# A change to a kernel

A Trainium2 kernel in raw Bass. Each change is traced through the code before it is run; then its result is given, and at the end why.

## The inputs

From the reference program:

~~~python
D_MODEL = 2048
BATCH = 1
SEQ = 256
DEPTH = 1
DEC_BATCH = 8
DEC_SEQ = 1
PAST_LEN = 2048
PAGE_SIZE = 128
CONV_WIDTH = D_MODEL // 2
RET_WIDTH = D_MODEL - CONV_WIDTH
RET_HEADS = 8
RET_HEAD_DIM = RET_WIDTH // RET_HEADS
CONV_K = 3
RET_CHUNK = 128
ROPE_BASE = 10000.0
IN_WIDTH = 3 * CONV_WIDTH + 4 * RET_WIDTH
PEER_HEADS = 8
PEER_NKEYS = 128
PEER_N = PEER_NKEYS * PEER_NKEYS
PEER_QDIM = 256
PEER_HALF = PEER_QDIM // 2
PEER_TOPK = 16
PEER_TOKEN_BLOCK = 128
EPS = 1e-6
GN_EPS = 1e-5
kernel_name = "hymba_conv_retention_peer_step"
_drawn_inputs = setup_inputs
def setup_inputs(seed: int = 0) -> dict:
    key = jax.random.key(seed)
    ks = jax.random.split(key, 16)
    f32 = jnp.float32
    nrm = lambda k, s, sc: jax.random.normal(k, s, f32) * sc
    return {
        'x_prompt': nrm(ks[0], (BATCH, SEQ, D_MODEL), 1.0),
        'x_sample': nrm(ks[1], (DEC_BATCH, DEC_SEQ, D_MODEL), 1.0),
        'state_conv': nrm(ks[2], (DEPTH, DEC_BATCH, CONV_K - 1, CONV_WIDTH), 1.0),
        'state_ret': nrm(ks[3], (DEPTH, DEC_BATCH, RET_HEADS, RET_HEAD_DIM, RET_HEAD_DIM), 1.0),
        'norm_mix_g': 1.0 + nrm(ks[4], (DEPTH, D_MODEL), 0.02),
        'w_in': nrm(ks[5], (DEPTH, D_MODEL, IN_WIDTH), D_MODEL ** -0.5),
        'conv_w': nrm(ks[6], (DEPTH, CONV_K, CONV_WIDTH), CONV_K ** -0.5),
        'ret_gn_g': 1.0 + nrm(ks[7], (DEPTH, RET_WIDTH), 0.02),
        'ret_gn_b': nrm(ks[8], (DEPTH, RET_WIDTH), 0.02),
        'w_out': nrm(ks[9], (DEPTH, D_MODEL, D_MODEL), D_MODEL ** -0.5),
        'norm_ffn_g': 1.0 + nrm(ks[10], (DEPTH, D_MODEL), 0.02),
        'peer_w_q': nrm(ks[11], (DEPTH, D_MODEL, PEER_HEADS * PEER_QDIM), D_MODEL ** -0.5),
        'peer_sub_keys': nrm(ks[12], (DEPTH, PEER_HEADS, 2, PEER_NKEYS, PEER_HALF), PEER_HALF ** -0.5),
        'peer_u': nrm(ks[13], (DEPTH, PEER_N, D_MODEL), D_MODEL ** -0.5),
        'peer_v': nrm(ks[14], (DEPTH, PEER_N, D_MODEL), PEER_HEADS ** -0.5),
        'norm_final_g': 1.0 + nrm(ks[15], (D_MODEL,), 0.02),
    }
def setup_inputs(seed=0):
    import zlib
    import numpy as np
    out = dict(_drawn_inputs(seed))
    spreads = {}
    factors = {'ret_gn_g': 11.877, 'ret_gn_b': 12.096, 'norm_final_g': 20.664, 'norm_ffn_g': 12.939}
    for name, (base, spread) in spreads.items():
        noise = np.random.default_rng([zlib.crc32(name.encode()), seed]).standard_normal(out[name].shape)
        drawn = base * np.exp(spread * noise) if base else spread * noise
        out[name] = __import__('jax').numpy.asarray(drawn.astype(out[name].dtype))
    for name, factor in factors.items():
        out[name] = (out[name] * factor).astype(out[name].dtype)
    return out
~~~

## The kernel

This version passes the check below. Parts that the changes do not touch are left out, as marked.

~~~python
from contextlib import ExitStack, contextmanager
import numpy as np
import concourse.bass as bass
from concourse import mybir
F32 = mybir.dt.float32
F32R = mybir.dt.float32r
U32 = mybir.dt.uint32
BF16 = mybir.dt.bfloat16
ALU = mybir.AluOpType
ACT = mybir.ActivationFunctionType
AX = mybir.AxisListType
P = 128
D = 2048
NPROMPT, NSAMPLE = 256, 8
T = NPROMPT + NSAMPLE
CH = D // P
HEADS = 8
HD = 128
PAST = 2048
NK, TOPK = 128, 16
SETS = 2 * HEADS
PICKS = HEADS * TOPK
EPS, GN_EPS = 1e-6, 1e-5
HALF = 8
HCOLS = HALF * P
RING = 4
BANKS = 4
SQ_RING = 4
GROUP = 8
GROUPS = NK // GROUP
SPAN = 64
GB = 8
BATCHES = T // GB
STAGED = 3
BLOCKS = BATCHES // STAGED
# ... lines 36 to 41 left out
T_HEADS, T_CONV, T_OUT, T_Q = 4 * HEADS, 3 * HEADS, CH, SETS
W_CONV = T_HEADS
W_OUT = W_CONV + T_CONV
# ... lines 45 to 54 left out
FREED_U0 = (T_HEADS + T_CONV) // BANKS
# ... lines 56 to 83 left out
TOK = ((0, 128), (128, 128), (256, 8))
# ... lines 85 to 87 left out
CONSTS = {}
# ... lines 89 to 98 left out
def shape_constants():
# ... lines 100 to 107 left out
    half = HD // 2
# ... lines 109 to 129 left out
class Chain:
    def __init__(self, eng, sem):
        self.eng, self.sem, self.base, self.k = eng, sem, 0, 0
    def did(self, ins):
        ins.then_inc(self.sem, 1)
        self.k += 1
    def wait(self):
        self.eng.wait_ge(self.sem, self.base + self.k)
    @contextmanager
    def fori(self, lo, hi, per):
        base, k = self.base, self.k
        with self.eng.Fori(lo, hi) as i:
# ... lines 142 to 145 left out
def build(nc, halves, xT, conv_state, ret_state, norm_mix, conv_w, gn_g, gn_b, norm_ffn, keysT, norm_fin,
          consts, out_yT, out_conv, out_pret, out_sret):
    with ExitStack() as ctx:
        def sb(name, shape, dt=F32, scope=ctx):
            return scope.enter_context(nc.sbuf_tensor(name, shape, dt))
        def sem(name):
            return ctx.enter_context(nc.semaphore(name))
        raw = sb("raw", [P, RING, HALF, P])
        whi = sb("whi", [P, RING, HALF, P], F32R)
        wlo = sb("wlo", [P, RING, HALF, P], F32R)
        xhi = sb("xhi", [P, CH, T], F32R)
        xlo = sb("xlo", [P, CH, T], F32R)
        acc = sb("acc", [P, CH, T])
        keep = sb("keep", [P, KEEP])
        gains = sb("gains", [P, 3, CH])
        stats = sb("stats", [P, 3, T])
        meansq, rstd, newton = stats[:, 0], stats[:, 1], stats[:, 2]
        total = newton
        i1T = sb("i1T", [P, T, 2], BF16)
        i2T = sb("i2T", [P, T, 2], BF16)
        gate_parts = stats[:].rearrange("p a t -> p (a t)").bitcast(BF16)\
            .rearrange("p (n t d) -> p n t d", n=PARTS, d=2)
# ... lines 168 to 176 stand in the diff
        qT = sb("qT", [P, T], F32, mix)
        swapped = sb("swapped", [P, T], F32, mix)
        rot = sb("rot", [P, T], F32, mix)
        v_tok = sb("v_tok", [P, 2, P], F32, mix)
        k_tok = sb("k_tok", [P, 2, P], F32, mix)
        vs_tok = sb("vs_tok", [NSAMPLE, P], F32, mix)
        ks_tok = sb("ks_tok", [NSAMPLE, P], F32, mix)
        v_diag = sb("v_diag", [NSAMPLE, NSAMPLE, P], F32, mix)
        scored = sb("scored", [P, 2, P], F32, mix)
        qx = sb("qx", [P, P], F32, mix)
        state1 = sb("state1", [P, P], F32, mix)
        state2 = sb("state2", [P, P], F32, mix)
        s_old = sb("s_old", [P, NSAMPLE, P], F32, mix)
        s_new = sb("s_new", [P, NSAMPLE, P], F32, mix)
        oT = sb("oT", [P, T], F32, mix)
        dev = sb("dev", [P, T], F32, mix)
        gnorm = sb("gnorm", [P, T], F32, mix)
        silu = sb("silu", [P, T], F32, mix)
        gn = sb("gn", [P, 2, HEADS], F32, mix)
        cw = sb("cw", [P, HEADS, 3], F32, mix)
        hcs = sb("hcs", [P, T], F32, mix)
        up = sb("up", [P, 2 + NPROMPT], F32, mix)
        us = sb("us", [P, 3, NSAMPLE], F32, mix)
        sconv = sb("sconv", [P, HEADS, 2, NSAMPLE], F32, mix)
        conv_out = sb("conv_out", [P, HEADS, 2 + 2 * NSAMPLE], F32, mix)
        yv = sb("yv", [P, T], F32, mix)
# ... lines 203 to 233 left out
        sc = carve(2, 2, NK)
# ... lines 235 to 275 left out
        bank = [ctx.enter_context(nc.psum_tensor(f"bank{b}", [P, 512], F32)) for b in range(8)]
        ones, ident, iota = (keep[:, CONSTS[n][0]:sum(CONSTS[n])] for n in ("ones", "ident", "iota"))
# ... lines 278 to 281 left out
        hi_done = sem("hi_done")
        lo_done = sem("lo_done")
        half_used = sem("half_used")
        bank_free = [sem(f"bank_free{b}") for b in range(BANKS)]
        keep_in = sem("keep_in")
        consts_in = sem("consts_in")
# ... lines 288 to 293 stand in the diff
        sq_ready = sem("sq_ready")
        sq_used = sem("sq_used")
        sq_summed = sem("sq_summed")
        sum_done = sem("sum_done")
        ms_ready = sem("ms_ready")
        root_ready = sem("root_ready")
        norm_ready = sem("norm_ready")
# ... lines 301 to 316 left out
        y_ready = sem("y_ready")
        x1_ready = sem("x1_ready")
        q_ready = sem("q_ready")
        sc_done = sem("sc_done")
        sc_ready = sem("sc_ready")
# ... lines 322 to 356 left out
        def wait_gates(eng, half):
            for i in range(2):
                eng.wait_ge(gates_stored[i], 16 * stored_of((half + 1) * BLOCKS, i))
# ... lines 360 to 365 left out
        def v_tile(g):
            last = isinstance(g, int) and g == GROUPS - 1
            return W_MAIN + g * TILES_ROUND + (0 if last else GROUP)
        @block.sync
        def _(sp):
            def x_block(c):
                sp.dma_start(acc[:, 4 * c:4 * c + 4, :], xT[:, 4 * c:4 * c + 4, :]).then_inc(x_in[c], 16)
            def first_half(s):
                sp.dma_start(raw[:, s], halves[s]).then_inc(raw_full[s], 16)
            sp.dma_start(gains[:, 0, :], norm_mix).then_inc(gain_in, 16)
# ... lines 376 to 406 left out
            for b in range(CH // 2):
                sp.wait_ge(y_out, b + 1)
                sp.dma_start(out_yT[:, 2 * b:2 * b + 2, :], acc[:, 2 * b:2 * b + 2, :]).then_inc(stored, 16)
# ... lines 410 to 413 left out
        def _(pool):
            pool.wait_ge(x_in[3], 16)
            pool.dma_start(tables[:], consts[:, KEEP:NCONST]).then_inc(consts_in, 16)
            for i, g in ((1, norm_ffn), (2, norm_fin)):
                pool.dma_start(gains[:, i, :], g).then_inc(consts_in, 16)
# ... lines 419 to 434 left out
            pool.wait_ge(y_ready, 2 * HEADS)
# ... lines 436 to 441 left out
            pool.wait_ge(sc_ready, SETS)
            for h in range(HEADS):
                pool.dma_start(packed[h * NSAMPLE:(h + 1) * NSAMPLE], samp[0:NSAMPLE, h]).then_inc(packed_in, 16)
            pool.wait_ge(packed_done, 1)
            for h in range(HEADS):
                rows = slice(h * NSAMPLE, (h + 1) * NSAMPLE)
                pool.dma_start(picks[0:NSAMPLE, :, 2, h], pkpicks[rows]).then_inc(unpacked_in, 16)
            def store_gates(b):
                half, i = b // BLOCKS, stage_of(b)
# ... lines 451 to 462 left out
        def _(act):
            def hi_half(r, off):
                s = off % RING
                act.wait_ge(raw_full[s], 16 * (r + off // RING + 1))
                if not (isinstance(r, int) and RING * r + off < RING):
                    act.wait_ge(half_used, RING * r + off - (RING - 1))
                nc.scalar.copy(whi[:, s], raw[:, s]).then_inc(hi_done, 1)
            def ahead(r, k):
                hi_half(r, 2 * k + 2)
                hi_half(r, 2 * k + 3)
            def tile_done(r, k):
                act.wait_ge(half_used, RING * r + 2 * k + 2)
            def squares_of(c, n, src):
                if not (isinstance(n, int) and n < CH + 2):
                    act.wait_ge(sq_used, n - 1)
                nc.scalar.activation(pair[:, c % 2], src, ACT.Square).then_inc(sq_ready, 1)
            def root(n):
                act.wait_ge(ms_ready, n)
                nc.scalar.activation(rstd, meansq, ACT.Abs_reciprocal_sqrt).then_inc(root_ready, 1)
            def load_root(n):
                nc.scalar.activation(warm[:, n + 1:n + 2], warm[:, 0:1], ACT.Abs_reciprocal_sqrt)
# ... lines 484 to 497 stand in the diff
                    hi_half(0, 1)
            def first_squares():
                hi_half(0, 2)
                hi_half(0, 3)
                for c in range(CH):
                    if c >= SQ_RING:
                        act.wait_ge(sq_used, c - SQ_RING + 1)
                    nc.scalar.activation(squares[:, c % SQ_RING], acc[:, c, :], ACT.Square).then_inc(sq_ready, 1)
                    if c == HALF - 1:
# ... lines 507 to 509 left out
                root(1)
                ahead(0, 3)
            def head(h):
                r, first = h * 2, isinstance(h, int) and h == 0
                tiles, att, norm = steps_of(h)
                if first:
                    first_squares()
                elif tiles:
                    ahead(r, 0)
                if att:
                    act.wait_ge(turned, h)
                    nc.scalar.copy(v_tok[:], bank[4][:, 0:2 * P].rearrange("p (c e) -> p c e", c=2))
                    nc.scalar.copy(vs_tok[:], bank[4][0:NSAMPLE, 2 * P:3 * P]).then_inc(tok_ready, 1)
# ... lines 523 to 526 left out
                if att:
                    act.wait_ge(st_done, h)
                    nc.scalar.copy(state1[:], bank[7][:, 0:P]).then_inc(s1_ready, 1)
                if tiles:
# ... lines 531 to 534 left out
                    if not first:
                        ahead(r, 2)
                if att:
                    act.wait_ge(o_done, h)
                    nc.scalar.copy(oT[:], bank[6][:, 0:T]).then_inc(o_ready, 1)
                    act.wait_ge(bank_free[3], h)
                    nc.scalar.activation(silu[:], silu[:], ACT.Silu).then_inc(silu_done, 1)
                if tiles:
                    tile_done(r, 2)
                    act.wait_ge(rot_ready, h * 2 + 1)
                    swap(2)
                    if not first:
                        ahead(r, 3)
# ... lines 548 to 552 left out
            with act.Fori(2, HEADS) as h:
                head(h)
            for h in range(HEADS, HEADS + 2):
                head(h)
            load_root(1)
            r0 = W_CONV // 2
            with act.Fori(0, HEADS // 4) as i:
                for j in range(4):
                    for n in range(3):
# ... lines 562 to 593 stand in the diff
            scores_out(SETS - 1, (SETS - 1) % 2)
            def gelu_out(r, k, g):
                tile_done(r, k)
                b = k % BANKS
                nc.scalar.activation(hid[:, slot_of(g, k)], bank[b][:, 0:T].unsqueeze(1), ACT.Gelu)\
                    .then_inc(bank_free[b], 1)
            def stage_out(n):
                act.wait_ge(gb_used, n + 1)
                b, t0 = n // STAGED, n % STAGED * GB
                i = stage_of(b)
                if t0 == 0 and stored_of(b, i):
                    act.wait_ge(gates_stored[i], 16 * stored_of(b, i))
                nc.scalar.copy(stages[i][:, :, t0:t0 + GB], bank[4 + n % 2][:].rearrange("p (t a) -> p a t", t=GB))\
# ... lines 607 to 610 left out
            for n in range(LEAD_TILES):
                r, k = C_LEAD // 2, n
                ahead(r, k)
                if n == EXP_AT:
                    act.wait_ge(gate_shift, 1)
                    nc.scalar.activation(pexp[:, 0:2], pshift[:, 0:2], ACT.Exp)
                    nc.scalar.activation(pexp[0:NSAMPLE, 2], pshift[0:NSAMPLE, 2], ACT.Exp).then_inc(gate_exp, 1)
# ... lines 618 to 624 left out
            def weigh_hi(g, j, freed, buf):
                for k in (2 * j, 2 * j + 1):
# ... lines 627 to 629 left out
                    nc.scalar.copy(expanded(buf)[0][:, k:k + 1], hid[:, slot_of(g, k)]).then_inc(wh_ready, 1)
# ... lines 631 to 657 left out
            for c in range(CH):
                if c % 2 == 0 and c // 2 < GROUP - 1:
                    ahead(r, c // 2)
                act.wait_ge(bank_free[c % BANKS],
# ... lines 662 to 667 left out
        def _(pe):
            def half(r, off, out, mh, ml, start, stop, waits=()):
                s = off % RING
                pe.wait_ge(lo_done, RING * r + off + 1)
                for c in range(HALF):
                    for sem_, need in (waits[c] if c in waits else ()):
                        pe.wait_ge(sem_, need)
                    nc.tensor.matmul(out, whi[:, s, c], mh[c], start=start and c == 0, stop=False)
                    nc.tensor.matmul(out, whi[:, s, c], ml[c], start=False, stop=False)
                    mm = nc.tensor.matmul(out, wlo[:, s, c], mh[c], start=False, stop=stop and c == HALF - 1)
                mm.then_inc(half_used, 1)
            def out_free(o4, off):
                if o4 is None or isinstance(o4, int) and BANKS * o4 + off < BANKS:
                    return
                pe.wait_ge(bank_free[off % BANKS], o4 + off // BANKS)
            def tile(r, k, o4, off, hi_, lo_, waits=({}, {}), between=None):
                out_free(o4, off)
                b = bank[off % BANKS][:, 0:T]
                half(r, 2 * k, b, [hi_[:, c, :] for c in range(HALF)], [lo_[:, c, :] for c in range(HALF)],
                     True, False, waits[0])
                if between:
                    between()
                half(r, 2 * k + 1, b, [hi_[:, HALF + c, :] for c in range(HALF)],
                     [lo_[:, HALF + c, :] for c in range(HALF)], False, True, waits[1])
            def sum_over_partitions(n):
                if n == 1:
                    pe.wait_ge(keep_in, 16)
                    pe.wait_ge(sq_used, CH)
                else:
                    pe.wait_ge(sq_used, n * CH)
                nc.tensor.matmul(bank[7][:, 0:T], ones, total, start=True, stop=True).then_inc(sum_done, 1)
            def norm_waits(base):
                return tuple({c: [(norm_ready, base + (s * HALF + c) // 2 + 1)] for c in range(0, HALF, 2)}
                             for s in range(2))
            def turn(p):
# ... lines 703 to 710 left out
                for t in range(2):
                    mm = nc.tensor.matmul(bank[6][:, t * P:(t + 1) * P], kT[:, t * P:(t + 1) * P],
                                          qT[:, t * P:(t + 1) * P], start=True, stop=True)
                mm.then_inc(turned, 1)
            def states(p):
# ... lines 716 to 721 left out
                for t in range(2):
                    mm = nc.tensor.matmul(bank[4 + t][:], ks_tok[:], v_diag[:, 4 * t:4 * t + 4, :],
                                          start=True, stop=True)
                mm.then_inc(st_done, 1)
            def outputs(p):
# ... lines 727 to 731 left out
                for b in range(NSAMPLE):
                    mm = nc.tensor.matmul(bank[6][:, NPROMPT + b:NPROMPT + b + 1], s_new[:, b],
                                          qT[:, NPROMPT + b:NPROMPT + b + 1], start=True, stop=True)
                mm.then_inc(o_done, 1)
# ... lines 736 to 739 left out
                pe.wait_ge(dsq_ready, p + 1)
                nc.tensor.matmul(bank[7][:, 0:T], ones, gnorm[:], start=True, stop=True).then_inc(var_done, 1)
            def head(h):
                r, first = h * 2, isinstance(h, int) and h == 0
                tiles, att, _ = steps_of(h)
                for k, part in enumerate((turn, states, outputs, mean)):
# ... lines 746 to 752 stand in the diff
            for h in range(2):
                head(h)
            with pe.Fori(2, HEADS) as h:
                head(h)
# ... lines 757 to 763 stand in the diff
                    w = ({}, {})
                    if first and k == 0:
# ... lines 766 to 776 stand in the diff
                    pe.wait_ge(sc_ready, j - 1)
                for t, (t0, n) in enumerate(TOK):
                    mm = nc.tensor.matmul(bank[4 + b][0:n, t * NK:(t + 1) * NK], qs[:, b, t0:t0 + n],
                                          keys_sb[:, j, :], start=True, stop=True)
                mm.then_inc(sc_done, 1)
            def query_tiles(i):
                first = isinstance(i, int) and i == 0
                for k in range(4):
                    w = norm_waits(CH // 2) if first and k == 0 else ({}, {})
                    if first:
                        pe.wait_ge(x1_ready, CH - BANKS + k + 1)
                    else:
# ... lines 789 to 802 stand in the diff
            score(SETS - 1, (SETS - 1) % 2)
            def batch(n, e):
                pe.wait_ge(gb_ready, n + 1)
                if not (isinstance(n, int) and n < 2):
                    pe.wait_ge(gb_out, n - 1)
                for t in range(GB):
                    o = bank[4 + e][:, t * SPAN:(t + 1) * SPAN]
                    for part in range(PARTS):
                        mm = nc.tensor.matmul(o, onehot2[:, e, t], gated1[:, e, part, t],
                                              start=part == 0, stop=part == PARTS - 1)
                mm.then_inc(gb_used, 1)
            for k in range(GROUP):
                if k < BANKS:
# ... lines 816 to 823 stand in the diff
                tile(C_LEAD // 2 + g * (GROUP // 2), k, FREED_U0 + g * (GROUP // BANKS), k, xhi, xlo)
            with pe.Fori(1, TURN_AT // GROUP) as g:
                for k in range(GROUP):
                    lead_tile(g, k)
            for n in range(TURN_AT // GROUP * GROUP, TURN_AT):
                lead_tile(n // GROUP, n % GROUP)
            pe.wait_ge(picks_ready, 1)
            for b, src in ((4, pick1), (5, pick2), (6, pgate)):
                for t, (t0, n) in enumerate(TOK):
                    flat = src[:, t].rearrange("p h k -> p (h k)")
                    mm = nc.tensor.transpose(bank[b][:, t0:t0 + n], flat[0:n], ident[0:n, 0:n])
            mm.then_inc(picks_turned, 1)
# ... lines 836 to 839 left out
            def v_tiles(r, k0, o4, off0, g, buf, hook):
                w_hi, w_lo = expanded(buf)
                for k in range(GROUP):
                    for s in range(2):
# ... lines 844 to 846 left out
                        half(r, 2 * (k0 + k) + s, bank[off % BANKS][:, 0:T], [w_hi[:, c] for c in range(GROUP)],
# ... lines 848 to 866 left out
            sum_over_partitions(3)
        @block.vector
        def _(dve):
# ... lines 870 to 872 left out
            def lo_half(r, off):
                s = off % RING
                dve.wait_ge(hi_done, RING * r + off + 1)
                v.tensor_tensor(wlo[:, s], raw[:, s], whi[:, s].bitcast(F32), ALU.subtract).then_inc(lo_done, 1)
            def ahead(r, k):
                lo_half(r, 2 * k + 2)
                lo_half(r, 2 * k + 3)
            def tile_done(r, k):
                dve.wait_ge(half_used, RING * r + 2 * k + 2)
            def mean_square(scale, eps, src, need):
                for s_, n_ in need:
                    dve.wait_ge(s_, n_)
                v.tensor_scalar(meansq, src, scale, eps, ALU.mult, ALU.add).then_inc(ms_ready, 1)
            def reciprocal_root(n, out=rstd):
                dve.wait_ge(root_ready, n)
                ch.did(v.tensor_tensor(newton, rstd, rstd, ALU.mult))
                ch.wait()
                ch.did(v.tensor_tensor(newton, newton, meansq, ALU.mult))
                ch.wait()
                ch.did(v.tensor_scalar(newton, newton, -0.5, 1.5, ALU.mult, ALU.add))
# ... lines 893 to 918 stand in the diff
                    lo_half(0, 1)
            def add_square(c, n, of):
                dve.wait_ge(sq_ready, n + 1)
                if c == 0:
                    v.tensor_copy(total, of).then_inc(sq_used, 1)
                else:
                    dve.wait_ge(sq_used, n)
                    v.tensor_tensor(total, total, of, ALU.add).then_inc(sq_used, 1)
            def first_norm():
                for c in range(CH):
                    add_square(c, c, squares[:, c % SQ_RING])
                    if c == HALF - 1:
# ... lines 931 to 933 left out
                mean_square(1.0 / D, EPS, bank[7][:, 0:T], [(sum_done, 1)])
                lo_half(0, 7)
                reciprocal_root(1, rx[:])
# ... lines 937 to 939 left out
                ch.did(v.tensor_tensor(four, four, rx[:].unsqueeze(1).to_broadcast([P, 4, T]), ALU.mult))
                ch.wait()
            def rotate(dst, b, cos, sin, n):
                dve.wait_ge(swap_ready, n + 1)
                if not (isinstance(n, int) and n == 0):
                    dve.wait_ge(rot_ready, n)
                v.tensor_tensor(dst[:], bank[b][:, 0:T], table(cos), ALU.mult).then_inc(bank_free[b], 1)
                ch.did(v.tensor_tensor(rot[:], swapped[:], table(sin), ALU.mult))
                ch.wait()
                v.tensor_tensor(dst[:], dst[:], rot[:], ALU.add).then_inc(rot_ready, 1)
            def of_head(name, p, n=1):
                return table(name)[:, bass.ds(p * n, n)]
            def attention_in(p):
# ... lines 953 to 960 left out
                v.tensor_tensor(v_diag[:], vs_tok[:].unsqueeze(1).to_broadcast([NSAMPLE, NSAMPLE, P]),
                                table("diag")[0:NSAMPLE].unsqueeze(2).to_broadcast([NSAMPLE, NSAMPLE, P]),
                                ALU.mult).then_inc(att_ready, 1)
            def new_states(p):
# ... lines 965 to 971 left out
                for t in range(2):
                    last = v.scalar_tensor_tensor(
# ... lines 974 to 976 left out
                last.then_inc(snew_ready, 1)
            def deviation(p):
                dve.wait_ge(o_ready, p + 1)
                dve.wait_ge(mean_done, p + 1)
                v.scalar_tensor_tensor(out=dev[:], in0=bank[7][:, 0:T], scalar=-1.0 / HD, in1=oT[:],
                                       op0=ALU.mult, op1=ALU.add).then_inc(dev_ready, 1)
            def normed(p):
                reciprocal_root(p + 2)
                if not (isinstance(p, int) and p == 0):
                    dve.wait_ge(y_ready, p)
                ch.did(v.tensor_tensor(yv[:], dev[:], rstd, ALU.mult))
                ch.wait()
                ch.did(v.tensor_scalar(yv[:], yv[:], gn[:, 0, bass.ds(p, 1)], gn[:, 1, bass.ds(p, 1)],
                                       ALU.mult, ALU.add))
                ch.wait()
# ... lines 992 to 994 left out
            def values_out(r):
                tile_done(r, 0)
                v.tensor_tensor(vT[:], bank[0][:, 0:T], rx[:], ALU.mult).then_inc(bank_free[0], 1)
            def gates_out(p):
                dve.wait_ge(half_used, RING * (p * 2) + 2 * BANKS)
                v.tensor_tensor(silu[:], bank[3][:, 0:T], rx[:], ALU.mult).then_inc(bank_free[3], 1)
            def head(h):
                r, first = h * 2, isinstance(h, int) and h == 0
# ... lines 1003 to 1012 left out
                if tiles and not first:
                    values_out(r)
                    ahead(r, 1)
# ... lines 1016 to 1021 left out
                if tiles:
                    if not first:
                        ahead(r, 2)
                    tile_done(r, 1)
                    rotate(kT, 1, "cosk", "sink", h * 2)
                    if not first:
                        ahead(r, 3)
                if att:
                    dve.wait_ge(o_done, h)
                if tiles:
                    tile_done(r, 2)
                    rotate(qT, 2, "cosq", "sinq", h * 2 + 1)
                    if first:
                        ahead(r, 3)
                        ch.did(v.tensor_tensor(rx2[:], rx[:], rx[:], ALU.mult))
                if att:
# ... lines 1038 to 1047 stand in the diff
                head(h)
            for h in range(HEADS, HEADS + 2):
                head(h)
            ch.did(v.memset(up[:, 0:2], 0.0))
            with ch.fori(0, HEADS // 4, 4 * 8) as i:
                r, o4 = W_CONV // 2 + i * 6, W_CONV // BANKS + i * 3
                for j in range(4):
                    c = i * 4 + j
                    sel = bass.ds(c, 1)
                    ahead(r, 3 * j)
                    dve.wait_ge(y_ready, HEADS + c)
                    ch.did(v.tensor_copy(us[:, 0:2, :], sconv[:, sel].rearrange("p c a b -> p (c a) b")))
                    ahead(r, 3 * j + 1)
                    bh, bc, bb = ((3 * j + n) % BANKS for n in range(3))
                    tile_done(r, 3 * j)
                    v.tensor_tensor(hcs[:], bank[bh][:, 0:T], rx2[:], ALU.mult).then_inc(bank_free[bh], 1)
                    tile_done(r, 3 * j + 1)
                    dve.wait_ge(bank_free[bh], o4 + (3 * j) // BANKS + 1)
                    ch.did(v.tensor_tensor(us[:, 2, :], bank[bc][:, NPROMPT:T], hcs[:, NPROMPT:T], ALU.mult))
                    v.tensor_tensor(up[:, 2:], bank[bc][:, 0:NPROMPT], hcs[:, 0:NPROMPT], ALU.mult)\
                        .then_inc(bank_free[bc], 1)
                    dve.wait_ge(bank_free[bc], o4 + (3 * j + 1) // BANKS + 1)
                    ch.wait()
# ... lines 1071 to 1074 left out
                    v.tensor_scalar(yv[:, 0:NPROMPT], up[:, 0:NPROMPT], taps[0], None, ALU.mult)
                    ch.did(v.tensor_scalar(yv[:, NPROMPT:], us[:, 0, :], taps[0], None, ALU.mult))
                    for n in range(1, 3):
                        ch.wait()
                        v.scalar_tensor_tensor(out=yv[:, 0:NPROMPT], in0=up[:, n:n + NPROMPT], scalar=taps[n],
                                               in1=yv[:, 0:NPROMPT], op0=ALU.mult, op1=ALU.add)
                        ch.did(v.scalar_tensor_tensor(out=yv[:, NPROMPT:], in0=us[:, n, :], scalar=taps[n],
                                                      in1=yv[:, NPROMPT:], op0=ALU.mult, op1=ALU.add))
                    ahead(r, 3 * j + 2)
                    tile_done(r, 3 * j + 2)
                    ch.wait()
                    v.tensor_tensor(yv[:], yv[:], bank[bb][:, 0:T], ALU.mult).then_inc(bank_free[bb], 1)
# ... lines 1087 to 1110 stand in the diff
            paced = [2 * C_LEAD + 2]
            def pace():
                n = paced[0]
                if n < 2 * (C_LEAD + BATCH_AT - 1) + 2:
                    lo_half(n // RING, n % RING)
                    paced[0] = n + 1
            def no_step():
                pass
            def top16(vals, idx, src, tmp, step=no_step):
                every = range(len(src))
                for t in every:
                    last = v.max(vals[t][:, 0:8], src[t])
                ch.did(last)
                hold()
                for t in every:
                    v.max_index(idx[t][:, 0:8], vals[t][:, 0:8], src[t])
                    last = v.match_replace(tmp[t], vals[t][:, 0:8], src[t], -3.0e38)
                ch.did(last)
                step()
                hold()
                for t in every:
                    last = v.max(vals[t][:, 8:16], tmp[t])
                ch.did(last)
                hold()
                for t in every:
                    last = v.max_index(idx[t][:, 8:16], vals[t][:, 8:16], tmp[t])
                return last
            def top_set(j, b, k, step=no_step):
                dve.wait_ge(sc_ready, j + 1)
                if not (isinstance(j, int) and j == 0):
                    dve.wait_ge(top_done, j)
                ch.wait()
                v.memset(idle, 0.0)
                top16([best4[:, t, k] for t in range(2)], [idx4[:, t, k] for t in range(2)],
                      [sc[:, b, t] for t in range(2)], [sc2[:, t] for t in range(2)], step).then_inc(top_done, 1)
            def keep_sets(i):
                dve.wait_ge(top_done, i * 4 + 4)
                heads = bass.ds(i * 2, 2)
                for t in range(2):
                    b4 = best4[:, t].rearrange("p (h c) k -> p h c k", c=2)
                    i4 = idx4[:, t].rearrange("p (h c) k -> p h c k", c=2)
                    v.tensor_copy(sval[:, t, heads], b4)
                    last = v.tensor_copy(sidx[:, t, heads], i4)
                ch.did(last)
            def query_tiles(i):
# ... lines 1156 to 1168 stand in the diff
            ch.wait()
            pace()
            def sums(out, lists, middle):
                first, second = lists
                at = 0
                for a0, na, nb in RECTS:
# ... lines 1175 to 1179 left out
                    last = v.tensor_tensor(o, first[place + (slice(a0, a0 + na),)].unsqueeze(k + 1).to_broadcast(shape),
                                           second[place + (slice(0, nb),)].unsqueeze(k).to_broadcast(shape), ALU.add)
                    at += na * nb
                return last
            def compare(n, m, with_, op):
                shape = [n, m * TOPK, TOPK // 2, 2]
                return v.tensor_tensor(marks[0:n, 0:m * TOPK * TOPK].rearrange("p (q a d) -> p q a d", a=TOPK // 2, d=2),
                                       twin[0:n, 0:m * TOPK].unsqueeze(2).to_broadcast(shape),
                                       with_[0:n].rearrange("p (a d) -> p a d", d=2).unsqueeze(1).to_broadcast(shape),
                                       op)
            def marked_sum(out, n, m, values, step):
                def view(x):
                    return x[0:n, 0:m * TOPK * TOPK].rearrange("p (m k a) -> p m k a", k=TOPK, a=TOPK)
                ch.did(v.tensor_tensor(view(marked), view(marks), values.to_broadcast([n, m, TOPK, TOPK]), ALU.mult))
                step()
                ch.wait()
                ch.did(v.tensor_reduce(out, view(marked), AX.X, ALU.add))
                ch.wait()
            def decode(n, m, places, ids1, ids2, out1, out2, step=no_step):
# ... lines 1199 to 1206 left out
                ch.wait()
                ch.did(compare(n, m, rows16[:, 0], ALU.is_ge))
                ch.wait()
# ... lines 1210 to 1213 left out
                ch.wait()
                ch.did(compare(n, m, iota16[:, 0:TOPK], ALU.is_equal))
                ch.wait()
# ... lines 1217 to 1220 left out
            for t in range(2):
                last = sums(cand[:, t], (sval[:, t, :, 0], sval[:, t, :, 1]), [P, HEADS])
            ch.did(last)
            def route(h):
                sel = slice(h, h + 1)
                ch.wait()
# ... lines 1227 to 1230 left out
                ch.wait()
# ... lines 1232 to 1239 left out
            last = top16([pkval[0:n, c] for c in range(2)], [pkidx[0:n, c] for c in range(2)],
                         [packed[0:n, c] for c in range(2)], [packed2[0:n, c] for c in range(2)], pace)
            ch.did(last)
            ch.wait()
# ... lines 1244 to 1249 left out
            ch.wait()
            ch.did(v.tensor_copy(pkplaces[0:n, 0], pkpos[0:n]))
            ch.wait()
# ... lines 1253 to 1259 left out
            ch.wait()
            dve.wait_ge(unpacked_in, 16 * HEADS)
            for n, t in ROWS:
                nt = t.stop - t.start
                last = v.tensor_tensor(pshift[0:n, t], pickv[0:n, t],
                                       pickv[0:n, t, :, 0:1].to_broadcast([n, nt, HEADS, TOPK]), ALU.subtract)
            last.then_inc(gate_shift, 1)
# ... lines 1267 to 1277 left out
            for n, t in ROWS:
                last = v.tensor_reduce(ptotal[0:n, t], pexp[0:n, t], AX.X, ALU.add)
            ch.did(last)
            ch.wait()
            for n, t in ROWS:
                last = v.reciprocal(precip[0:n, t], ptotal[0:n, t])
            ch.did(last)
            ch.wait()
            for n, t in ROWS:
                nt = t.stop - t.start
                last = v.tensor_tensor(pgate[0:n, t], pexp[0:n, t],
                                       precip[0:n, t].unsqueeze(3).to_broadcast([n, nt, HEADS, TOPK]), ALU.mult)
            last.then_inc(picks_ready, 1)
# ... lines 1291 to 1298 left out
            ch.wait()
            ch.did(v.tensor_tensor(gate_rest[:, 0], bank[6][:, 0:T], gate_parts[:, 0, :, 0], ALU.subtract))
            ch.wait()
            ch.did(v.tensor_copy(gate_parts[:, 1], twice(gate_rest[:, 0])))
            ch.wait()
            ch.did(v.tensor_tensor(gate_parts[:, 2], twice(gate_rest[:, 0]), gate_parts[:, 1], ALU.subtract))
            ch.wait()
            def batch_in(n):
                half, b, e = n // BATCHES, n % BATCHES, n % 2
# ... lines 1308 to 1318 left out
                ch.wait()
                shape = [P, GB, SPAN // 2, 2]
                for part in range(PARTS):
                    last = v.tensor_tensor(gated1[:, e, part].rearrange("p t (a d) -> p t a d", d=2),
# ... lines 1323 to 1325 left out
                last.then_inc(gb_ready, 1)
# ... lines 1327 to 1335 left out
            def weigh(g, j, buf):
                if j < QUAD:
                    for k in (2 * j, 2 * j + 1):
# ... lines 1339 to 1344 left out
                        v.tensor_tensor(one, one, here[:, k // QUAD, :, k % QUAD], ALU.mult).then_inc(gt_ready, 1)
                if 0 < j <= QUAD:
                    hi, lo = expanded(buf)
                    for k in (2 * j - 2, 2 * j - 1):
                        dve.wait_ge(wh_ready, g * GROUP + k + 1)
                        v.tensor_tensor(lo[:, k:k + 1], hid[:, slot_of(g, k)], hi[:, k:k + 1].bitcast(F32),
                                        ALU.subtract).then_inc(w_ready, 1)
            def add_out(r, k, off, j):
                dve.wait_ge(half_used, RING * r + 2 * k + j % 2 + 1)
                v.tensor_tensor(acc[:, j, :], bank[off % BANKS][:, 0:T], acc[:, j, :], ALU.add)\
                    .then_inc(bank_free[off % BANKS], 1)
# ... lines 1356 to 1403 left out
            for b in range(CH // 2):
                two = acc[:, 2 * b:2 * b + 2, :]
                v.tensor_tensor(two, two, rstd.unsqueeze(1).to_broadcast([P, 2, T]), ALU.mult).then_inc(y_out, 1)
# ... lines 1407 to 1465 left out
~~~

## The check

Each version is built for the chip and then run in the instruction-level simulator with its race detector on. The run must end, and the outputs must be finite and agree with the reference within bounds. A version can fail by a data race, a semaphore race, a deadlock, NaN or inf, wrong values, a read of memory that it has not written, or a refusal by the build. The simulator fills memory that was never written with NaN and refuses most reads of bytes that still belong to an earlier tile.

## Change 1, to the kernel above

~~~diff
--- before.py
+++ after.py
@@ -168,9 +168,10 @@
         iota16 = sb("iota16", [P, NK], BF16)
         pair = sb("pair", [P, 2, T])
         warm = sb("warm", [P, 4])
+        r_tok = sb("r_tok", [P, 3])
         mix = ExitStack()
-        yhi = sb("yhi", [P, 2 * HEADS, T], F32R, mix)
-        ylo = sb("ylo", [P, 2 * HEADS, T], F32R, mix)
+        xghi = sb("xghi", [P, CH, T], F32R, mix)
+        xglo = sb("xglo", [P, CH, T], F32R, mix)
         tables = sb("tables", [P, NCONST - KEEP], F32, mix)
         vT = sb("vT", [P, T], F32, mix)
         kT = sb("kT", [P, T], F32, mix)
@@ -288,6 +289,10 @@
         gain_in = sem("gain_in")
         warm_set = sem("warm_set")
         xh_ready = sem("xh_ready")
+        x2_ready = sem("x2_ready")
+        x2h_ready = sem("x2h_ready")
+        r_turned = sem("r_turned")
+        r_tok_ready = sem("r_tok_ready")
         silu_done = sem("silu_done")
         x_in = [sem(f"x_in{c}") for c in range(4)]
         keys_in = sem("keys_in")
@@ -484,14 +489,16 @@
             def swap(k):
                 nc.scalar.copy(swapped[0:64], bank[k][64:128, 0:T])
                 nc.scalar.copy(swapped[64:128], bank[k][0:64, 0:T]).then_inc(swap_ready, 1)
+            def times_gains(i, c):
+                nc.scalar.activation(xghi[:, c, :], acc[:, c, :], ACT.Identity, scale=gains[:, i, c:c + 1])\
+                    .then_inc(xh_ready, 1)
             act.wait_ge(warm_set, 1)
             load_root(0)
             act.wait_ge(gain_in, 16)
             for c in range(CH):
                 if c % 4 == 0:
                     act.wait_ge(x_in[c // 4], 16)
-                nc.scalar.activation(xhi[:, c, :], acc[:, c, :], ACT.Identity, scale=gains[:, 0, c:c + 1])\
-                    .then_inc(xh_ready, 1)
+                times_gains(0, c)
                 if c == 3:
                     hi_half(0, 0)
                 if c == 11:
@@ -562,32 +569,40 @@
                         k = 3 * j + n
                         ahead(r0 + i * 6, k)
             r0 = W_OUT // 2
-            with act.Fori(0, CH // 4) as i:
-                for k in range(4):
-                    ahead(r0 + i * 2, k)
-                    act.wait_ge(x1_ready, i * 4 + k + 1)
-                    squares_of(k, CH + i * 4 + k, acc[:, i * 4 + k, :])
-            root(HEADS + 2)
+            for c in range(CH):
+                ahead(r0, c)
+                act.wait_ge(x1_ready, c + 1)
+                squares_of(c, CH + c, acc[:, c, :])
+                times_gains(1, c)
             samp_sets = samp.rearrange("p h c k -> p (h c) k")
             def scores_out(j, b):
                 act.wait_ge(sc_done, j + 1)
                 if not isinstance(j, int) or j >= 2:
                     act.wait_ge(top_done, j - 1)
-                nc.scalar.copy(sc[:, b, 0:2], bank[4 + b][:, 0:2 * NK].rearrange("p (t k) -> p t k", t=2))
-                nc.scalar.copy(samp_sets[0:NSAMPLE, bass.ds(j, 1)],
-                               bank[4 + b][0:NSAMPLE, 2 * NK:3 * NK].unsqueeze(1)).then_inc(sc_ready, 1)
+                if isinstance(j, int) and j == 0:
+                    act.wait_ge(r_tok_ready, 1)
+                for t in range(2):
+                    nc.scalar.activation(sc[:, b, t], bank[4 + b][:, t * NK:(t + 1) * NK], ACT.Identity,
+                                         scale=r_tok[:, t:t + 1])
+                nc.scalar.activation(samp_sets[0:NSAMPLE, bass.ds(j, 1)],
+                                     bank[4 + b][0:NSAMPLE, 2 * NK:3 * NK].unsqueeze(1), ACT.Identity,
+                                     scale=r_tok[0:NSAMPLE, 2:3]).then_inc(sc_ready, 1)
             r0 = W_Q // 2
             act.wait_ge(keys_in, 32)
             def query_tiles(i):
                 for k in range(4):
                     ahead(r0 + i * 2, k)
+                    first = isinstance(i, int) and i == 0
+                    if first and k == 0:
+                        root(HEADS + 2)
                     tile_done(r0 + i * 2, k)
-                    first = isinstance(i, int) and i == 0
                     if not (first and k < 2):
                         act.wait_ge(sc_done, i * 4 + k - 1)
                     nc.scalar.copy(qs[:, k % 2], bank[k][:, 0:T]).then_inc(q_ready, 1)
                     if not (first and k == 0):
                         scores_out(i * 4 + k - 1, (k - 1) % 2)
+                    act.wait_ge(x2_ready, i * 4 + k + 1)
+                    nc.scalar.copy(xhi[:, bass.ds(i * 4 + k, 1), :], pair[:, k % 2].unsqueeze(1)).then_inc(x2h_ready, 1)
             query_tiles(0)
             with act.Fori(1, SETS // 4) as i:
                 query_tiles(i)
@@ -746,7 +761,7 @@
                     if att:
                         part(h - 1)
                     if tiles:
-                        tile(r, k, h, k, xhi, xlo, norm_waits(0) if first and k == 0 else ({}, {}),
+                        tile(r, k, h, k, xghi, xglo, norm_waits(0) if first and k == 0 else ({}, {}),
                              (lambda: sum_over_partitions(1)) if first and k == 2 else None)
                 if att:
                     variance(h - 1)
@@ -757,7 +772,7 @@
             head(HEADS)
             with pe.Fori(0, HEADS // 4) as i:
                 for k in range(12):
-                    tile(W_CONV // 2 + i * 6, k, W_CONV // BANKS + i * 3, k, xhi, xlo)
+                    tile(W_CONV // 2 + i * 6, k, W_CONV // BANKS + i * 3, k, xghi, xglo)
             def out_tiles(i):
                 first = isinstance(i, int) and i == 0
                 for k in range(4):
@@ -766,11 +781,10 @@
                         w = tuple({c: [(y_ready, s * HALF + c + 1)] for c in range(HALF)} for s in range(2))
                     if not first:
                         pe.wait_ge(x1_ready, i * 4 + k - 3)
-                    tile(W_OUT // 2 + i * 2, k, FREED_U0 if first else None, k, yhi, ylo, w)
+                    tile(W_OUT // 2 + i * 2, k, FREED_U0 if first else None, k, xhi, xlo, w)
             out_tiles(0)
             with pe.Fori(1, CH // 4) as i:
                 out_tiles(i)
-            sum_over_partitions(2)
             def score(j, b):
                 pe.wait_ge(q_ready, j + 1)
                 if not isinstance(j, int) or j >= 2:
@@ -789,14 +803,21 @@
                         pe.wait_ge(q_ready, i * 4 + k - 3)
                     b = bank[k][:, 0:T]
                     r = W_Q // 2 + i * 2
-                    half(r, 2 * k, b, [xhi[:, c, :] for c in range(HALF)], [xlo[:, c, :] for c in range(HALF)],
+                    half(r, 2 * k, b, [xghi[:, c, :] for c in range(HALF)], [xglo[:, c, :] for c in range(HALF)],
                          True, False, w[0])
-                    if not (first and k == 0):
+                    if first and k == 0:
+                        sum_over_partitions(2)
+                    else:
                         if first and k == 1:
+                            pe.wait_ge(x2_ready, 1)
+                            for t, (t0, n) in enumerate(TOK):
+                                mm = nc.tensor.matmul(bank[7][0:n, t:t + 1], rstd[:, t0:t0 + n], ident[:, 0:1],
+                                                      start=True, stop=True)
+                            mm.then_inc(r_turned, 1)
                             pe.wait_ge(keys_in, 32)
                         score(i * 4 + k - 1, (k - 1) % 2)
-                    half(r, 2 * k + 1, b, [xhi[:, HALF + c, :] for c in range(HALF)],
-                         [xlo[:, HALF + c, :] for c in range(HALF)], False, True, w[1])
+                    half(r, 2 * k + 1, b, [xghi[:, HALF + c, :] for c in range(HALF)],
+                         [xglo[:, HALF + c, :] for c in range(HALF)], False, True, w[1])
             query_tiles(0)
             with pe.Fori(1, SETS // 4) as i:
                 query_tiles(i)
@@ -816,8 +837,9 @@
                     pe.wait_ge(q_ready, SETS - BANKS + k + 1)
                     b = bank[k][:, 0:T]
                     for s in range(2):
+                        w = {c: [(norm_ready, CH + s * HALF + c + 1)] for c in range(HALF)} if k == 0 else {}
                         half(C_LEAD // 2, 2 * k + s, b, [xhi[:, s * HALF + c, :] for c in range(HALF)],
-                             [xlo[:, s * HALF + c, :] for c in range(HALF)], s == 0, s == 1)
+                             [xlo[:, s * HALF + c, :] for c in range(HALF)], s == 0, s == 1, w)
                 else:
                     tile(C_LEAD // 2, k, FREED_U0, k, xhi, xlo)
             def lead_tile(g, k):
@@ -893,26 +915,14 @@
                 ch.wait()
                 ch.did(v.tensor_tensor(out, rstd, newton, ALU.mult))
                 ch.wait()
-            def normalise(i):
-                for b in range(CH // 2):
-                    if i or b:
-                        dve.wait_ge(norm_ready, i * (CH // 2) + b)
-                    for c in range(2):
-                        last = v.scalar_tensor_tensor(out=pair[:, c], in0=acc[:, 2 * b + c, :],
-                                                      scalar=gains[:, i, 2 * b + c:2 * b + c + 1],
-                                                      in1=rstd, op0=ALU.mult, op1=ALU.mult)
-                    ch.did(last)
-                    ch.wait()
-                    ch.did(v.tensor_copy(xhi[:, 2 * b:2 * b + 2, :], pair[:]))
-                    ch.wait()
-                    v.tensor_tensor(xlo[:, 2 * b:2 * b + 2, :], pair[:], xhi[:, 2 * b:2 * b + 2, :].bitcast(F32),
-                                    ALU.subtract).then_inc(norm_ready, 1)
-            for c in range(CH):
-                dve.wait_ge(xh_ready, c + 1)
-                ins = v.scalar_tensor_tensor(out=xlo[:, c, :], in0=acc[:, c, :], scalar=gains[:, 0, c:c + 1],
-                                             in1=xhi[:, c, :].bitcast(F32), op0=ALU.mult, op1=ALU.subtract)
+            def times_gains_low(i, c):
+                dve.wait_ge(xh_ready, i * CH + c + 1)
+                ins = v.scalar_tensor_tensor(out=xglo[:, c, :], in0=acc[:, c, :], scalar=gains[:, i, c:c + 1],
+                                             in1=xghi[:, c, :].bitcast(F32), op0=ALU.mult, op1=ALU.subtract)
                 if c % 2:
                     ins.then_inc(norm_ready, 1)
+            for c in range(CH):
+                times_gains_low(0, c)
                 if c == 3:
                     lo_half(0, 0)
                 if c == 11:
@@ -1038,10 +1048,10 @@
                     deviation(h - 1)
             def split_y(c):
                 ch.wait()
-                ch.did(v.tensor_copy(yhi[:, bass.ds(c, 1), :], yv[:].unsqueeze(1)))
-                ch.wait()
-                v.tensor_tensor(ylo[:, bass.ds(c, 1), :], yv[:].unsqueeze(1),
-                                yhi[:, bass.ds(c, 1), :].bitcast(F32), ALU.subtract).then_inc(y_ready, 1)
+                ch.did(v.tensor_copy(xhi[:, bass.ds(c, 1), :], yv[:].unsqueeze(1)))
+                ch.wait()
+                v.tensor_tensor(xlo[:, bass.ds(c, 1), :], yv[:].unsqueeze(1),
+                                xhi[:, bass.ds(c, 1), :].bitcast(F32), ALU.subtract).then_inc(y_ready, 1)
             for h in range(2):
                 head(h)
             with ch.fori(2, HEADS, 10) as h:
@@ -1087,24 +1097,27 @@
                     dve.wait_ge(bank_free[bb], o4 + (3 * j + 2) // BANKS + 1)
                     ch.did(v.tensor_tensor(yv[:], yv[:], rx[:], ALU.mult))
                     split_y(HEADS + c)
-            def out_tiles(i):
-                for k in range(4):
-                    r = W_OUT // 2 + i * 2
-                    ahead(r, k)
-                    tile_done(r, k)
-                    c = acc[:, bass.ds(i * 4 + k, 1), :]
-                    v.tensor_tensor(c, bank[k][:, 0:T].unsqueeze(1), c, ALU.add).then_inc(x1_ready, 1)
-                    if not isinstance(i, int):
-                        add_square(k + 3, CH + i * 4 + k - 1, pair[:, (k + 3) % 2])
-                    elif k:
-                        add_square(k - 1, CH + k - 1, pair[:, (k - 1) % 2])
-            out_tiles(0)
-            with dve.Fori(1, CH // 4) as i:
-                out_tiles(i)
+            for c in range(CH):
+                ahead(W_OUT // 2, c)
+                tile_done(W_OUT // 2, c)
+                v.tensor_tensor(acc[:, c, :], bank[c % BANKS][:, 0:T], acc[:, c, :], ALU.add).then_inc(x1_ready, 1)
+                if c:
+                    add_square(c - 1, CH + c - 1, pair[:, (c - 1) % 2])
+                    times_gains_low(1, c - 1)
             add_square(CH - 1, 2 * CH - 1, pair[:, 1])
-            mean_square(1.0 / D, EPS, bank[7][:, 0:T], [(sum_done, 2)])
-            reciprocal_root(HEADS + 2)
-            normalise(1)
+            times_gains_low(1, CH - 1)
+            def x2_product(n, e):
+                if not (isinstance(n, int) and n < 2):
+                    dve.wait_ge(norm_ready, CH + n - 1)
+                c = bass.ds(n, 1)
+                v.scalar_tensor_tensor(out=pair[:, e:e + 1], in0=acc[:, c, :],
+                                       scalar=gains[:, 1, c], in1=rstd.unsqueeze(1),
+                                       op0=ALU.mult, op1=ALU.mult).then_inc(x2_ready, 1)
+            def x2_low(n, e):
+                dve.wait_ge(x2h_ready, n + 1)
+                c = bass.ds(n, 1)
+                v.tensor_tensor(xlo[:, c, :], pair[:, e:e + 1], xhi[:, c, :].bitcast(F32), ALU.subtract)\
+                    .then_inc(norm_ready, 1)
             def hold():
                 ch.wait()
                 v.memset(idle, 0.0)
@@ -1156,13 +1169,23 @@
                 for k in range(4):
                     ahead(W_Q // 2 + i * 2, k)
                     if isinstance(i, int) and k == 0:
+                        mean_square(1.0 / D, EPS, bank[7][:, 0:T], [(sum_done, 2)])
+                        reciprocal_root(HEADS + 2)
+                        x2_product(0, 0)
                         continue
+                    x2_product(i * 4 + k, k % 2)
+                    x2_low(i * 4 + k - 1, (k - 1) % 2)
+                    if isinstance(i, int) and k == 1:
+                        dve.wait_ge(r_turned, 1)
+                        v.tensor_copy(r_tok[:, 0:2], bank[7][:, 0:2])
+                        v.tensor_copy(r_tok[0:NSAMPLE, 2:3], bank[7][0:NSAMPLE, 2:3]).then_inc(r_tok_ready, 1)
                     top_set(i * 4 + k - 1, (k - 1) % 2, (k - 1) % 4)
                     if k == 0:
                         keep_sets(i - 1)
             query_tiles(0)
             with ch.fori(1, SETS // 4, 4 * 3 + 1) as i:
                 query_tiles(i)
+            x2_low(CH - 1, 1)
             pace()
             top_set(SETS - 1, 1, 3, pace)
             keep_sets(SETS // 4 - 1)
~~~

### Trace

1. Hunks in order.
- `r_tok` [P,3] is added, and `yhi`/`ylo` become `xghi`/`xglo` [P,CH,T]. `xhi`/`xlo` stay outside `mix`.
- Four semaphores are added: `x2_ready`, `x2h_ready`, `r_turned`, `r_tok_ready`.
- ACT: `times_gains(i, c)` writes `xghi`. The out loop becomes 16 static trips. `scores_out` scales by `r_tok`. `root(HEADS + 2)` moves into query tile 0, and each query tile copies `pair` to `xhi`.
- PE: head, conv and query tiles read `xghi`, out tiles read `xhi`. `sum_over_partitions(2)` moves between two halves, three small matmuls go into bank 7, and the first lead tile waits on `norm_ready`.
- DVE: `normalise` goes. `times_gains_low`, `x2_product` and `x2_low` come, y is split into `xhi`/`xlo`, and bank 7 is copied to `r_tok`.

2. Is space an issue? CH = 2*HEADS = 16, so the renamed pair keeps its size. `r_tok` is 12 bytes per partition. Growth is tiny and the total cannot be formed.

3. Who fills `gains[:, 1]` before ACT first reads it? The Pool DMA does, on `consts_in`. ACT's `times_gains(1, c)` follows `act.wait_ge(x1_ready, c + 1)`, a DVE increment. The removed DVE `normalise(1)` read the same bytes with no wait of its own. Every printed line from the DVE out tiles to it lacks a `consts_in` wait, so DVE's wait stood earlier. That orders ACT through DVE.

4. First pass counts. `xh_ready` reaches 16 and `norm_ready` 8. PE `norm_waits(0)` asks 1..8, and `xglo` pairs are signalled on odd c. DVE is in order, so the even chunk is covered.

5. y in `xhi`. `split_y(c)` writes chunk c, then `y_ready` is c+1. PE out tile 0 waits `s * HALF + c + 1`, 1..16. Head and conv tiles no longer read `xhi`, so the early y writes hit no reader.

6. Out loop. c=0: ACT waits `x1_ready` 1, writes `pair[0]` (`sq_ready` 17), then `xghi[0]` (`xh_ready` 17). DVE at c=1 adds tile 1, then `add_square(0, 16)` waits 17 and gives `sq_used` 17, and `times_gains_low(1, 0)` waits `xh_ready` 17. ACT at c=2 (n=18) waits `sq_used` 17 before rewriting `pair[0]`. At c=15, n=31 waits 30, which is `add_square(14-1)`'s count, the last user of `pair[1]`. At the end `sq_used` is 32, `xh_ready` 32, `norm_ready` 16. Can ACT overwrite `xghi` while PE still reads it for conv? `x1_ready` 1 follows out tile 0, and the Trainium skill's TensorE page says matmuls complete in program order, so conv reads have ended.

7. Weight ring. `ahead(r0, c)` for c=15 yields offsets 32 and 33, exactly halves 0 and 1 of `W_Q // 2`. Bank index is `c % BANKS`, matching PE's `k`. PE tile c waits `x1_ready` c-3 before reuse. These agree.

8. Can query tile 0 deadlock? PE half 0 needs `norm_ready` 9..12 and the prepared half, then `sum_over_partitions(2)` needs `sq_used` 32, present. ACT does `ahead`, then `root(10)` before `tile_done`. DVE after `ahead` waits `sum_done` 2, writes `meansq` (`ms_ready` 10), ACT replies with `root_ready` 10, DVE finishes `rstd` with `ch.wait()`, then `x2_product(0, 0)` gives `x2_ready` 1. `newton` overwrites `total` only after `sum_done`. PE half 1 needs nothing from this. ACT then copies `qs[0]`, waits `x2_ready` 1, writes `xhi[0]`, `x2h_ready` 1. No cycle.

9. Tile 1. PE half 2, then waits `x2_ready` 1 and issues the matmuls. DVE: `x2_product(1, 1)`, `x2_low(0, 0)` (`x2h_ready` 1, gives `norm_ready` 17), `r_turned`, two copies, `r_tok_ready`. PE scores 0 after `q_ready` 1. ACT after `tile_done` copies `qs[1]`, scales with `r_tok`, gives `sc_ready` 1, then waits `x2_ready` 2, already issued before DVE's `top_set(0)`. It closes.

10. Middle and last trips. n=2: `x2_product` waits `norm_ready` 17, so `pair[0]` was consumed by both ACT and `x2_low(0)`. n=8 waits 23, `x2_low(6)`, issued one tile earlier. n=15 waits 30. ACT's `x2_ready` 9 at n=8 comes from DVE after `top_set(6)`, which needs `sc_ready` 7 from ACT's previous tile. After the loop `x2_low(15, 1)` waits `x2h_ready` 16 and brings `norm_ready` to 32. `ch.fori` keeps 4*3+1: three `did` per `top_set`, one in `keep_sets`; the new helpers add none.

11. May `xhi`/`xlo` be overwritten while y is read? `x2_ready` 1 follows DVE's `tile_done` for out tile 15, which completes those reads. Lead tile 0 waits `CH + s * HALF + c + 1`, 17..32, per chunk. Later lead tiles follow on PE.

12. `r_tok` matmul: `rstd[:, t0:t0+n]` is [128,n], `ident[:, 0:1]` is [128,1], output [n,1] = rstd of partition 0. The ones-matmul makes all partitions equal. Column 2 covers partitions 0..7, and only `r_tok[0:NSAMPLE, 2:3]` is read. Bank 7: the sum's reader finished before `x2_ready`; DVE reads after `r_turned`. Each group is one `start=True` matmul, so the bit clearing that the Trainium skill's PSUM page describes harms no sum. PE cannot collide with DVE there, since the following scores use banks 4 and 5.

13. Operands: `gains[:, 1, c]` with `ds(n,1)` is [P,1]; `in1` is [P,1,T], and `acc[:, c, :]` and `pair[:, e:e+1]` have the same shape. Both tensors and the scalar are in SBUF from partition 0. ACT reads PSUM with a [P,1] SBUF scale, which is legal.

14. Values: q from x1·g without the root, scores linear in q, then times rstd per token, gives the former scores. Lead tiles receive x1·g·rstd, split hi/lo as before.

15. Lifetime: `xghi` now lives through the query tiles where `yhi` was dead. `qs`, `sc2` and keys are allocated in left-out lines, as is the region that `sc` is carved from, perhaps over `mix` bytes. The keys DMA starts at `y_ready` 16, when out tiles still read `yhi`, so keys at least cannot lie there. For `qs`, `sc` and the top-k lists the printed lines do not decide. Buffers used after `top_set(15)` are ordered behind the last `xghi` read through `sc_ready` 16.

16. `rstd` aliases `gate_parts` and must survive to `x2_product(15)`. Gate writes come later on DVE, after the picks. It holds.

17. Weighing: counts, ring and engine order agree. The riskiest new access is `xghi` read in query tiles against hidden overlays; the `y_ready` 16 point covers only keys. Among printed accesses the riskiest is the `pair` reuse, closed by `dve.wait_ge(norm_ready, CH + n - 1)`. The forecast is a pass, with the hidden overlay as the residual risk of a race.

Verdict before the run: it passes the check (chance of passing: 77 in 100).

### Result

The version passed the check. It also gave the right result on a Trainium2 chip.

## Why change 1 passed

A near version deadlocked:

~~~text
DeadlockException: Deadlock detected!
simulate(): machine quiescent with 53 timeline(s) still parked — deadlock:
  core 0 I-1507: parked on SemWait { wait: SyncWait { sync_type: semaphore, id: 130, ant_name: Some("ms_ready"), wait_mode: sem_ge_imm, wait_value: Some(10), wait_reg: None }, receive_overhead_ns: 8 }
  core 0 I-22300: parked on SemWait { wait: SyncWait { sync_type: semaphore, id: 104, ant_name: Some("hi_done"), wait_mode: sem_ge_imm, wait_value: Some(147), wait_reg: None }, receive_overhead_ns: 7 }
[cut]
~~~

From that version to this one:

~~~diff
--- before.py
+++ after.py
@@ -575,5 +575,4 @@
                 squares_of(c, CH + c, acc[:, c, :])
                 times_gains(1, c)
-            root(HEADS + 2)
             samp_sets = samp.rearrange("p h c k -> p (h c) k")
             def scores_out(j, b):
@@ -594,6 +593,8 @@
                 for k in range(4):
                     ahead(r0 + i * 2, k)
+                    first = isinstance(i, int) and i == 0
+                    if first and k == 0:
+                        root(HEADS + 2)
                     tile_done(r0 + i * 2, k)
-                    first = isinstance(i, int) and i == 0
                     if not (first and k < 2):
                         act.wait_ge(sc_done, i * 4 + k - 1)
~~~

The place most likely to break is the start of query tile 0, where ACT and DVE trade weight halves and the second norm's root. This change moves DVE's `mean_square(1.0 / D, EPS, bank[7][:, 0:T], [(sum_done, 2)])` behind `ahead(W_Q // 2 + i * 2, k)`. `W_Q` is 32 + 24 + 16 = 72, so r = 36 and DVE's first `lo_half(36, 2)` waits `hi_done` 4·36 + 2 + 1 = 147. ACT raises it in its own `ahead(r0 + i * 2, k)`, which the version keeps before `root(HEADS + 2)`. From PE that `ahead` needs only `half_used` 143 and 144, both given by the out tiles.

In the near version `root(HEADS + 2)` stood before the query tiles. ACT waited for `ms_ready` 10, which only DVE's later `mean_square` gives, while DVE waited for `hi_done` 147, which only ACT's later `ahead` gives. The message shows exactly these two waits; that I-1507 is ACT's and I-22300 DVE's is likely, by the code. The earlier kernel could keep the root there because its DVE ran `mean_square` before `query_tiles(0)`.

The deciding rule comes from the code: each engine passes its waits in program order, so two engines' opposite waits need matching order.

The trace in hindsight. The forecast was right. Step 8 decided it: "ACT does `ahead`, then `root(10)` before `tile_done`", with DVE waiting for `sum_done` 2 only after its own `ahead`. The recounted numbers stand: offsets 32 and 33, `sq_used` 32, `norm_ready` 17 to 32, three `did` per `top_set`. Step 3 ("DVE's wait stood earlier") and step 15 (overlays over `mix`, and the start of the keys DMA) rest on left-out lines. The pass settles both doubts for the simulated schedule; the chip run adds only a right result. Step 8 did not name the 147 that makes the order fragile.

To carry over. When a statistic is moved behind one engine's weight-ring preparation, check that the engine answering it also prepares those halves before it waits for the statistic, or the two waits close a cycle.
